# A change to a kernel

A Trainium2 kernel in raw Bass for eight cores. Each change is traced through the code before it is run; then its result is given, and at the end why.

## The inputs

From the reference program:

~~~python
D_MODEL = 1024
BATCH = 1
SEQ = 2048
DEPTH = 1
CHUNK = 64
N_MIXERS = 4
EXPAND = 2
D_INNER = EXPAND * D_MODEL
EPS = 1e-6
CONV_K = 31
FOX_HEAD_DIM = 128
FOX_HEADS = D_INNER // FOX_HEAD_DIM
QUERY_BLOCK = 128
GLA_HEADS = 4
GLA_KEY_DIM = D_INNER // 2
GLA_DK = GLA_KEY_DIM // GLA_HEADS
GLA_DV = D_INNER // GLA_HEADS
GLA_GATE_RANK = 16
GLA_GATE_NORM = 16.0
LRU_CONV_K = 4
LRU_BLOCKS = 16
LRU_BLOCK_W = D_INNER // LRU_BLOCKS
LRU_C = 8.0
kernel_name = "hybrid_interleaved_conv_fox_gla_rglru"
_drawn_inputs = setup_inputs
def setup_inputs(seed: int = 0) -> dict:
    key = jax.random.key(seed)
    ks = iter(jax.random.split(key, 40))
    f32 = jnp.float32
    def nrm(shape, scale):
        return jax.random.normal(next(ks), shape, f32) * scale
    def gain(shape):
        return 1.0 + nrm(shape, 0.01)
    n0, n1, n2, n3 = _count(0), _count(1), _count(2), _count(3)
    E, D = D_INNER, D_MODEL
    a0 = jax.random.uniform(next(ks), (n3, E), f32, 0.9, 0.999)
    s = a0 ** (1.0 / LRU_C)
    lam = jnp.log(s) - jnp.log1p(-s)
    return {
        "x": nrm((BATCH, SEQ, D), 1.0),
        "norm_g": gain((DEPTH, D)),
        "final_g": gain((D,)),
        "conv_w_in": nrm((n0, D, 3 * E), D ** -0.5),
        "conv_w_dw": nrm((n0, CONV_K, E), CONV_K ** -0.5),
        "conv_b_dw": nrm((n0, E), 0.02),
        "conv_ln_g": gain((n0, E)),
        "conv_ln_b": nrm((n0, E), 0.02),
        "conv_w_out": nrm((n0, E, D), E ** -0.5),
        "fox_w_in": nrm((n1, D, 4 * E + FOX_HEADS), D ** -0.5),
        "fox_b_f": 2.0 + nrm((n1, FOX_HEADS), 0.5),
        "fox_w_out": nrm((n1, E, D), E ** -0.5),
        "gla_w_in": nrm((n2, D, 2 * GLA_KEY_DIM + 2 * E), D ** -0.5),
        "gla_w_g1": nrm((n2, D, GLA_GATE_RANK), D ** -0.5),
        "gla_w_g2": nrm((n2, GLA_GATE_RANK, GLA_KEY_DIM), GLA_GATE_RANK ** -0.5),
        "gla_b_g": nrm((n2, GLA_KEY_DIM), 0.02),
        "gla_gn_g": gain((n2, GLA_DV)),
        "gla_w_out": nrm((n2, E, D), E ** -0.5),
        "lru_w_in": nrm((n3, D, 2 * E), D ** -0.5),
        "lru_w_conv": nrm((n3, LRU_CONV_K, E), LRU_CONV_K ** -0.5),
        "lru_b_conv": nrm((n3, E), 0.02),
        "lru_w_a": nrm((n3, LRU_BLOCKS, LRU_BLOCK_W, LRU_BLOCK_W), LRU_BLOCK_W ** -0.5),
        "lru_b_a": nrm((n3, E), 0.02),
        "lru_w_x": nrm((n3, LRU_BLOCKS, LRU_BLOCK_W, LRU_BLOCK_W), LRU_BLOCK_W ** -0.5),
        "lru_b_x": nrm((n3, E), 0.02),
        "lru_lam": lam,
        "lru_w_out": nrm((n3, E, D), E ** -0.5),
    }
def setup_inputs(seed=0):
    import zlib
    import numpy as np
    out = dict(_drawn_inputs(seed))
    spreads = {}
    factors = {'norm_g': 24.663,
     'final_g': 200.0,
     'conv_b_dw': 46.43,
     'conv_ln_g': 200.0,
     'conv_ln_b': 129.333}
    for name, (base, spread) in spreads.items():
        noise = np.random.default_rng([zlib.crc32(name.encode()), seed]).standard_normal(out[name].shape)
        drawn = base * np.exp(spread * noise) if base else spread * noise
        out[name] = __import__('jax').numpy.asarray(drawn.astype(out[name].dtype))
    for name, factor in factors.items():
        out[name] = (out[name] * factor).astype(out[name].dtype)
    return out
~~~

## The kernel

This version passes the check below.

~~~python
from contextlib import ExitStack
import concourse.bass as bass
from concourse import mybir
CORES = 8
P = 128
SEQ = 2048
D = 1024
E = 2048
TAPS = 31
EPS = 1e-6
BLOCKS = E // P
PAIRS = BLOCKS // 2
KD = D // P
TOK = SEQ // CORES
TILES = TOK // P
PAD = 32
T = PAD + TOK
FIRST = PAD - (TAPS - 1)
X_PIECES = 4
KX = KD // X_PIECES
XC = 96
X_COLS = T // XC
BANK = 512
PART_A, PART_B, PART_G = 0, 1, 2
GATES_AFTER_PAIR = (0, 1, 1, 1, 1, 1, 1, 1)
FULL_CHUNKS = (0,)
FULL_GATES = tuple(range(6, 16))
ACT_TAPS = 14
DVE_TAPS = TAPS - ACT_TAPS
ADDS = ACT_TAPS // 2
ACT_STEP, DVE_STEP = 3.3, 3.3
LOOK = 3
RAW, SPLIT, PROD, PACC, SQ, UBANKS = 6, 7, 4, 6, 4, 4
POOL_LO = tuple(range(SPLIT))
POOL_LO_FIRST = 3
SHIFT_PAIRS = 2
CENTER_PAIRS = 3
MERGE_AT = 8
Y_GROUPS = [(0, 1), (1, 2)] + [(c, c + 2) for c in range(2, BLOCKS, 2)]
LAST_K = 4
def chunk_order():
    order, gates = [], iter(range(BLOCKS))
    for p in range(PAIRS):
        for blk in (2 * p, 2 * p + 1):
            order += [(PART_B, blk), (PART_A, blk)]
        order += [(PART_G, next(gates)) for _ in range(GATES_AFTER_PAIR[p])]
    return order + [(PART_G, blk) for blk in gates]
ORDER = chunk_order()
N_IN = len(ORDER)
N_ALL = N_IN + BLOCKS
AT = {chunk: i for i, chunk in enumerate(ORDER)}
FULL = [i < N_IN and (i in FULL_CHUNKS or ORDER[i][0] == PART_G and ORDER[i][1] in FULL_GATES) for i in range(N_ALL)]
RAW_GATES = sum(GATES_AFTER_PAIR[:PAIRS - 1])
def nth_split(i):
    return i - sum(FULL[:i])
SPLIT_CHUNKS = [i for i in range(N_ALL) if not FULL[i]]
EARLY = SPLIT_CHUNKS[nth_split(N_IN) + SPLIT - 1] + 1
def lo_on_pool(i):
    return i >= N_IN and i - N_IN in POOL_LO
def nth_lo(i):
    return sum(lo_on_pool(j) == lo_on_pool(i) for j in SPLIT_CHUNKS if j < i)
TAP, MERGE, CENTER = "tap", "merge", "center"
def conv_order():
    order = []
    for p in range(PAIRS):
        for n in range(2 * DVE_TAPS):
            order.append((TAP, p, n // 2, n % 2))
            if p and n == MERGE_AT:
                order += [(MERGE, p - 1, 0, side) for side in range(2)]
            if p == CENTER_PAIRS and n > MERGE_AT and (n - MERGE_AT) % 3 == 0 and (n - MERGE_AT) // 3 <= CENTER_PAIRS:
                order.append((CENTER, (n - MERGE_AT) // 3 - 1, 0, 0))
    return order + [(MERGE, PAIRS - 1, 0, side) for side in range(2)]
CONV = conv_order()
CONV_AT = {step: n for n, step in enumerate(CONV)}
def paced(count, budget, ready, fixed, cost):
    done, until, left = 0, [], 0.0
    for step in range(N_IN):
        left = min(left, 0.0) + budget - fixed(step)
        while done < count and left > 0 and ready(done) <= step:
            done, left = done + 1, left - cost
        until.append(done)
    return until
def split_next(step):
    return not FULL[step + LOOK] and not lo_on_pool(step + LOOK)
ACT_UNTIL = paced(2 * ACT_TAPS * PAIRS, ACT_STEP, lambda n: AT[PART_A, 2 * (n // (2 * ACT_TAPS)) + 1] + 2,
                  lambda i: 0.95 * (not FULL[i + LOOK]) + 0.28 * (ORDER[i][0] != PART_A), 0.41)
def dve_ready(n):
    what, p, _, _ = CONV[n]
    if what == MERGE:
        return next((i + 2 for i in range(N_IN) if ACT_UNTIL[i] >= 2 * ACT_TAPS * (p + 1)), N_IN)
    return AT[PART_A, 2 * p + 1] + 1
DVE_UNTIL = paced(len(CONV), DVE_STEP, dve_ready,
                  lambda i: 1.14 * split_next(i) + 0.37 * (ORDER[i][0] == PART_A), 0.40)
def step_of(n):
    return next((i for i in range(N_IN) if DVE_UNTIL[i] > n), N_IN)
def centered_at(p):
    return CONV_AT[(CENTER, p, 0, 0) if p < CENTER_PAIRS else (MERGE, p, 0, 1)]
SHIFT_STEP = step_of(CONV_AT[MERGE, SHIFT_PAIRS - 1, 0, 1]) + 1
SQUARE_STEP = [max(step_of(centered_at(p)) + 1, step_of(centered_at(0)) + 1 + p) for p in range(PAIRS)]
SUM_STEP = [step + 1 for step in SQUARE_STEP]
assert SHIFT_STEP + 2 <= step_of(CONV_AT[TAP, CENTER_PAIRS, 0, 0]) < N_IN
def conv_block_kernel(nc, xT, x_rows, ident_in, vec_in, w_dw, final_g, w_in, w_out, out):
    f32, f32r = mybir.dt.float32, mybir.dt.float32r
    ALU, ACT = mybir.AluOpType, mybir.ActivationFunctionType
    ctx = ExitStack()
    with ctx:
        base = 16512
        used = [base]
        def place(name, cols, dtype, at=None):
            if at is None:
                at = used[0]
                used[0] = at + 4 * cols
            return nc.alloc_sbuf_tensor_at(name, [P, cols], dtype, offset=at)
        act_at = used[0]
        x_sb = place("x_sb", KD * T, f32)
        h = place("h", KD * T, f32)
        h_hi = place("h_hi", KD * T, f32r)
        h_lo = place("h_lo", KD * T, f32r)
        w_raw = place("w_raw", RAW * D, f32)
        w_hi = place("w_hi", SPLIT * D, f32r)
        w_lo = place("w_lo", SPLIT * D, f32r)
        v_at = used[0]
        v = place("v", BLOCKS * T, f32)
        sig = place("sig", 2 * T, f32)
        prod_at = used[0]
        prod = place("prod", PROD * 2 * TOK, f32)
        pacc = place("pacc", PACC * 2 * TOK, f32)
        c_at = used[0]
        conv = place("conv", BLOCKS * TOK, f32)
        gate = place("gate", BLOCKS * TOK, f32)
        ident = place("ident", P, f32)
        wdw = place("wdw", BLOCKS * TAPS, f32)
        vec = place("vec", 3 * BLOCKS + KD, f32)
        ones = place("ones", P, f32)
        ones_e = place("ones_e", P, f32)
        ones_s = place("ones_s", P, f32)
        shift = place("shift", TOK, f32)
        msq = place("msq", TOK, f32)
        diag = place("diag", X_COLS * XC, f32)
        stat = place("stat", 64, f32)
        assert used[0] <= 229344, used[0]
        x_sq = place("x_sq", KD * T, f32, c_at)
        x_sum = place("x_sum", T, f32, prod_at)
        y_hi = place("y_hi", BLOCKS * TOK, f32r, act_at)
        y_lo = place("y_lo", BLOCKS * TOK, f32r, act_at + 4 * BLOCKS * TOK)
        rows = place("rows", TILES * D, f32, v_at)
        fin_g = place("fin_g", D, f32, v_at + 4 * TILES * D)
        sq = place("sq", SQ * 2 * TOK, f32)
        var_bc = place("var_bc", TOK, f32)
        assert used[0] <= 229344, used[0]
        bdw, lng, lnb, nrm = vec[:, 0:16], vec[:, 16:32], vec[:, 32:48], vec[:, 48:56]
        half4, x_eps, x_r = stat[:, 0:4], stat[0:XC, 4:4 + X_COLS], stat[0:XC, 8:8 + X_COLS]
        v_var, v_eps, v_r = stat[:, 24:24 + TILES], stat[:, 12:12 + TILES], stat[:, 14:14 + TILES]
        row_ss, row_eps, row_r = stat[:, 16:20], stat[:, 20:22], stat[:, 22:24]
        u = [ctx.enter_context(nc.psum_tensor(f"u{n}", [P, BANK], f32)) for n in range(UBANKS)]
        acc = [ctx.enter_context(nc.psum_tensor(f"acc{n}", [P, BANK], f32)) for n in range(2)]
        bc_ps = ctx.enter_context(nc.psum_tensor("bc_ps", [P, BANK], f32))
        col_ps = ctx.enter_context(nc.psum_tensor("col_ps", [P, BANK], f32))
        def part(t, n, size):
            return t[:, n * size:(n + 1) * size]
        def hk(t, k, lo=FIRST):
            return t[:, k * T + lo:(k + 1) * T]
        def stationary(t, i, k):
            at = (nth_split(i) % SPLIT) * D + k * P
            return t[:, at:at + P]
        def tap(c, k):
            return v[:, c * T + FIRST + k:c * T + FIRST + k + TOK]
        def weight(c, k):
            return wdw[:, c * TAPS + k:c * TAPS + k + 1]
        def blocks_in(t, g):
            lo, hi = Y_GROUPS[g]
            return t[:, lo * TOK:hi * TOK]
        def blocks_of(t):
            return t.rearrange("p (c t) -> p c t", t=TOK)
        def over(ps, n):
            return ps.unsqueeze(1).broadcast_to([P, n, TOK])
        def sem(name):
            return ctx.enter_context(nc.semaphore(name))
        vec_in_sem, ident_loaded, wdw_in, fin_in = sem("vec_in"), sem("ident_in"), sem("wdw_in"), sem("fin_in")
        x_in = [sem(f"x_in{n}") for n in range(X_PIECES)]
        w_in_sem = [sem(f"w_in{n}") for n in range(RAW)]
        rows_in, rows_out = [sem(f"rows_in{n}") for n in range(TILES)], sem("rows_out")
        const_set, x_squared, x_added, x_col = sem("const_set"), sem("x_squared"), sem("x_added"), sem("x_col")
        x_eps_set, x_rstd, x_diag, x_bc = sem("x_eps_set"), sem("x_rstd"), sem("x_diag"), sem("x_bc")
        x_gained, h_set, h_hi_set, h_lo_set = sem("x_gained"), sem("h_set"), sem("h_hi_set"), sem("h_lo_set")
        hi_set, lo_set, lo_set_pool, mm_done = sem("hi_set"), sem("lo_set"), sem("lo_set_pool"), sem("mm_done")
        sig_ready, v_ready, gate_ready, raw_silu = sem("sig_ready"), sem("v_ready"), sem("gate_ready"), sem("raw_silu")
        prod_ready, pool_added, tap_done = sem("prod_ready"), sem("pool_added"), sem("tap_done")
        conv_done, shift_bc, shift_set, centered = sem("conv_done"), sem("shift_bc"), sem("shift_set"), sem("centered")
        squared, square_used, mean_sq = sem("squared"), sem("square_used"), sem("mean_sq")
        var_set, var_col = sem("var_set"), sem("var_col")
        v_eps_set, v_rstd, v_diag, v_bc = sem("v_eps_set"), sem("v_rstd"), sem("v_diag"), sem("v_bc")
        mean_off, scaled, swished, gated = sem("mean_off"), sem("scaled"), sem("swished"), sem("gated")
        y_hi_set, y_lo_set, out_done = sem("y_hi_set"), sem("y_lo_set"), sem("out_done")
        fin_scaled, summed, row_sq = sem("fin_scaled"), sem("summed"), sem("row_sq")
        row_eps_set, row_rstd, row_done = sem("row_eps_set"), sem("row_rstd"), sem("row_done")
        def wait_loaded(eng, i):
            eng.wait_ge(w_in_sem[i % RAW], 16 * (i // RAW + 1))
        def wait_lo(eng, i):
            eng.wait_ge(lo_set_pool if lo_on_pool(i) else lo_set, nth_lo(i) + 1)
        def wait_used(eng, i):
            eng.wait_ge(mm_done, i + 1)
        def wait_drained(eng, i):
            kind, blk = ORDER[i]
            eng.wait_ge({PART_A: v_ready, PART_B: sig_ready, PART_G: gate_ready}[kind], blk + 1)
        def free_split_slot(eng, i):
            n = nth_split(i)
            if n >= SPLIT:
                wait_used(eng, SPLIT_CHUNKS[n - SPLIT])
        def adds_through(p, j, side):
            return 2 * ADDS * p + 2 * (j - 1) + side + 1
        def taps_through(p, j, side):
            return 2 * DVE_TAPS * p + 2 * j + side + 1
        def wait_centered(eng, p):
            if p < CENTER_PAIRS:
                eng.wait_ge(centered, p + 1)
            else:
                eng.wait_ge(conv_done, 2 * p + 2)
        block = ctx.enter_context(nc.Block())
        @block.sync
        def _(sp):
            def load_w(i):
                if i >= RAW:
                    wait_used(sp, i - RAW) if FULL[i - RAW] else wait_lo(sp, i - RAW)
                if i < N_IN:
                    kind, blk = ORDER[i]
                    src = w_in[kind * BLOCKS + blk]
                else:
                    src = w_out[i - N_IN]
                sp.dma_start(part(w_raw, i % RAW, D), src).then_inc(w_in_sem[i % RAW], 16)
            sp.dma_start(vec[:, :], vec_in).then_inc(vec_in_sem, 16)
            for n in range(X_PIECES):
                sp.dma_start(part(x_sb, n, KX * T), xT[n]).then_inc(x_in[n], 16)
            load_w(0)
            sp.dma_start(ident[:, :], ident_in).then_inc(ident_loaded, 16)
            load_w(1)
            sp.dma_start(wdw[:, :], w_dw).then_inc(wdw_in, 16)
            for i in range(2, N_ALL - LAST_K):
                load_w(i)
            sp.wait_ge(conv_done, BLOCKS)
            sp.dma_start(fin_g[:, :], final_g.partition_broadcast(P)).then_inc(fin_in, 16)
            for t in range(TILES):
                sp.dma_start(part(rows, t, D), x_rows[t * P:(t + 1) * P, :]).then_inc(rows_in[t], 16)
            for i in range(N_ALL - LAST_K, N_ALL):
                load_w(i)
            for t in range(TILES):
                for b in range(2):
                    sp.wait_ge(row_done, 2 * t + b + 1)
                    sp.dma_start(out[t * P:(t + 1) * P, b * BANK:(b + 1) * BANK],
                                 part(rows, 2 * t + b, BANK)).then_inc(rows_out, 16)
            sp.wait_ge(rows_out, 2 * TILES * 16)
        @block.scalar
        def _(act):
            def make_hi(i):
                if FULL[i]:
                    return
                wait_loaded(act, i)
                free_split_slot(act, i)
                nc.scalar.activation(part(w_hi, nth_split(i) % SPLIT, D), part(w_raw, i % RAW, D), ACT.Copy)\
                  .then_inc(hi_set, 1)
            def drain(i):
                kind, blk = ORDER[i]
                if kind == PART_A:
                    return
                act.wait_ge(mm_done, i + 1)
                if kind == PART_B:
                    if blk >= 2:
                        act.wait_ge(v_ready, blk - 1)
                    nc.scalar.activation(part(sig, blk % 2, T)[:, FIRST:T], u[i % UBANKS][:, FIRST:T], ACT.Sigmoid)\
                      .then_inc(sig_ready, 1)
                else:
                    nc.scalar.activation(part(gate, blk, TOK), u[i % UBANKS][:, 0:TOK],
                                         ACT.Copy if blk < RAW_GATES else ACT.Silu).then_inc(gate_ready, 1)
            def products(lo, hi):
                for r in range(lo, hi):
                    p, n = r // (2 * ACT_TAPS), r % (2 * ACT_TAPS)
                    j, s, side = n // 4, n % 4 // 2, n % 2
                    c, k = 2 * p + s, 2 * j + side
                    if k == 0:
                        act.wait_ge(v_ready, c + 1)
                        if c >= PACC:
                            act.wait_ge(conv_done, c - PACC + 1)
                    if j == 0:
                        dst = part(pacc, c % PACC, 2 * TOK)
                    else:
                        fill = 2 * (ADDS - 1) * p + 2 * (j - 1) + s
                        if side == 0 and fill >= PROD:
                            p0, n0 = (fill - PROD) // (2 * (ADDS - 1)), (fill - PROD) % (2 * (ADDS - 1))
                            act.wait_ge(pool_added, adds_through(p0, n0 // 2 + 1, n0 % 2))
                        dst = part(prod, fill % PROD, 2 * TOK)
                    dst = dst[:, side * TOK:(side + 1) * TOK]
                    if k == 0:
                        nc.scalar.activation(dst, tap(c, k), ACT.Identity, scale=weight(c, k), bias=bdw[:, c:c + 1])\
                          .then_inc(prod_ready, 1)
                    else:
                        nc.scalar.activation(dst, tap(c, k), ACT.Copy, scale=weight(c, k)).then_inc(prod_ready, 1)
            def square(p):
                wait_centered(act, p)
                if p >= SQ:
                    act.wait_ge(square_used, p - SQ + 1)
                nc.scalar.activation(part(sq, p % SQ, 2 * TOK), part(conv, p, 2 * TOK), ACT.Square).then_inc(squared, 1)
            for n in range(X_PIECES):
                act.wait_ge(x_in[n], 16)
                nc.scalar.activation(part(x_sq, n, KX * T), part(x_sb, n, KX * T), ACT.Square).then_inc(x_squared, 1)
            for i in range(LOOK - 1):
                make_hi(i)
            for n in range(X_PIECES):
                act.wait_ge(h_set, n + 1)
                nc.scalar.activation(part(h_hi, n, KX * T), part(h, n, KX * T), ACT.Copy).then_inc(h_hi_set, 1)
            make_hi(LOOK - 1)
            act.wait_ge(wdw_in, 16)
            for i in range(N_IN):
                if i:
                    drain(i - 1)
                make_hi(i + LOOK)
                products(ACT_UNTIL[i - 1] if i else 0, ACT_UNTIL[i])
                if i == SHIFT_STEP + 1:
                    act.wait_ge(shift_bc, 1)
                    nc.scalar.activation(shift[:, :], bc_ps[:, 0:TOK], ACT.Copy).then_inc(shift_set, 1)
                for p in range(PAIRS):
                    if SQUARE_STEP[p] == i:
                        square(p)
            drain(N_IN - 1)
            products(ACT_UNTIL[N_IN - 1], 2 * ACT_TAPS * PAIRS)
            for p in range(PAIRS - 1):
                if SQUARE_STEP[p] >= N_IN:
                    square(p)
            for i in range(N_IN + LOOK, EARLY):
                make_hi(i)
            act.wait_ge(gate_ready, RAW_GATES)
            nc.scalar.activation(gate[:, 0:RAW_GATES * TOK], gate[:, 0:RAW_GATES * TOK], ACT.Silu).then_inc(raw_silu, 1)
            square(PAIRS - 1)
            act.wait_ge(square_used, PAIRS)
            nc.scalar.activation(msq[:, :], bc_ps[:, 0:TOK], ACT.Square).then_inc(mean_sq, 1)
            def swish(g):
                act.wait_ge(scaled, g + 1)
                for c in range(*Y_GROUPS[g]):
                    nc.scalar.activation(part(conv, c, TOK), part(conv, c, TOK), ACT.Silu,
                                         scale=lng[:, c:c + 1], bias=lnb[:, c:c + 1]).then_inc(swished, 1)
            def split_y(g):
                act.wait_ge(gated, g + 1)
                if g == 0:
                    wait_used(act, N_IN - 1)
                nc.scalar.activation(blocks_in(y_hi, g), blocks_in(conv, g), ACT.Copy).then_inc(y_hi_set, 1)
            swish(0)
            for g in range(len(Y_GROUPS)):
                if g + 1 < len(Y_GROUPS):
                    swish(g + 1)
                split_y(g)
                if g >= 2 and EARLY + g - 2 < N_ALL:
                    make_hi(EARLY + g - 2)
            for i in range(EARLY + len(Y_GROUPS) - 2, N_ALL):
                make_hi(i)
            for t in range(TILES):
                for b in range(2):
                    act.wait_ge(summed, 2 * t + b + 1)
                    nc.scalar.activation(u[2 * t + b][:, :], part(rows, 2 * t + b, BANK), ACT.Square,
                                         accum_out=row_ss[:, 2 * t + b:2 * t + b + 1]).then_inc(row_sq, 1)
        @block.vector
        def _(dve):
            def make_lo(i):
                if FULL[i] or lo_on_pool(i):
                    return
                dve.wait_ge(hi_set, nth_split(i) + 1)
                slot = nth_split(i) % SPLIT
                nc.vector.tensor_tensor(part(w_lo, slot, D), part(w_raw, i % RAW, D),
                                        part(w_hi, slot, D).bitcast(f32), ALU.subtract).then_inc(lo_set, 1)
            def glu(i):
                kind, blk = ORDER[i]
                if kind != PART_A:
                    return
                dve.wait_ge(mm_done, i + 1)
                dve.wait_ge(sig_ready, blk + 1)
                nc.vector.tensor_tensor(part(v, blk, T)[:, FIRST:T], u[i % UBANKS][:, FIRST:T],
                                        part(sig, blk % 2, T)[:, FIRST:T], ALU.mult).then_inc(v_ready, 1)
            def conv_steps(lo, hi):
                for what, p, j, side in CONV[lo:hi]:
                    c = 2 * p + side
                    if what == TAP:
                        conv_tap(p, j, side, c)
                    elif what == MERGE:
                        dve.wait_ge(pool_added, adds_through(p, ADDS, side))
                        dve.wait_ge(tap_done, taps_through(p, DVE_TAPS - 1, side))
                        nc.vector.tensor_tensor(part(conv, c, TOK), part(conv, c, TOK),
                                                part(pacc, c % PACC, 2 * TOK)[:, 0:TOK], ALU.add).then_inc(conv_done, 1)
                    else:
                        dve.wait_ge(shift_set, 1)
                        dve.wait_ge(conv_done, 2 * p + 2)
                        piece = blocks_of(part(conv, p, 2 * TOK))
                        nc.vector.tensor_tensor(piece, piece, over(shift[:, :], 2), ALU.subtract).then_inc(centered, 1)
            def conv_tap(p, j, side, c):
                a, k = acc[side][:, 0:TOK], ACT_TAPS + j
                if j:
                    dve.wait_ge(tap_done, taps_through(p, j - 1, side))
                else:
                    dve.wait_ge(v_ready, c + 1)
                    if p:
                        dve.wait_ge(tap_done, taps_through(p - 1, DVE_TAPS - 1, side))
                if j == 0 and p < CENTER_PAIRS:
                    nc.vector.tensor_scalar(a, tap(c, k), weight(c, k), None, op0=ALU.mult).then_inc(tap_done, 1)
                elif j == 0:
                    dve.wait_ge(shift_set, 1)
                    nc.vector.scalar_tensor_tensor(out=a, in0=tap(c, k), scalar=weight(c, k), in1=shift[:, :],
                                                   op0=ALU.mult, op1=ALU.subtract).then_inc(tap_done, 1)
                else:
                    nc.vector.scalar_tensor_tensor(out=a if j < DVE_TAPS - 1 else part(conv, c, TOK), in0=tap(c, k),
                                                   scalar=weight(c, k), in1=a, op0=ALU.mult, op1=ALU.add)\
                      .then_inc(tap_done, 1)
            nc.vector.memset(half4, -0.5).then_inc(const_set, 1)
            nc.vector.memset(ones[:, :], 1.0).then_inc(const_set, 1)
            nc.vector.memset(ones_e[:, :], 1.0 / E).then_inc(const_set, 1)
            nc.vector.memset(ones_s[:, :], 1.0 / (2 * P * SHIFT_PAIRS)).then_inc(const_set, 1)
            for n in range(1, X_PIECES):
                dve.wait_ge(x_squared, n + 1)
                if n > 1:
                    dve.wait_ge(x_added, n - 1)
                nc.vector.tensor_tensor(part(x_sq, 0, KX * T), part(x_sq, 0, KX * T), part(x_sq, n, KX * T), ALU.add)\
                  .then_inc(x_added, 1)
            dve.wait_ge(x_added, X_PIECES - 1)
            nc.vector.tensor_tensor(x_sum[:, :], x_sq[:, 0:T], x_sq[:, T:2 * T], ALU.add).then_inc(x_added, 1)
            dve.wait_ge(x_col, 1)
            nc.vector.tensor_scalar(x_eps, col_ps[0:XC, 0:X_COLS], 1.0 / D, EPS, op0=ALU.mult, op1=ALU.add)\
              .then_inc(x_eps_set, 1)
            dve.wait_ge(ident_loaded, 16)
            dve.wait_ge(x_rstd, 1)
            for n in range(X_COLS):
                nc.vector.tensor_scalar(diag[0:XC, n * XC:(n + 1) * XC], ident[0:XC, 0:XC], x_r[:, n:n + 1], None,
                                        op0=ALU.mult).then_inc(x_diag, 1)
            make_lo(0)
            make_lo(1)
            dve.wait_ge(x_bc, 1)
            for n in range(X_PIECES + 1):
                if n < X_PIECES:
                    dve.wait_ge(x_gained, KX * (n + 1))
                    piece = part(h, n, KX * T).rearrange("p (k t) -> p k t", t=T)
                    nc.vector.tensor_tensor(piece, piece, bc_ps[:, 0:T].unsqueeze(1).broadcast_to([P, KX, T]), ALU.mult)\
                      .then_inc(h_set, 1)
                if n:
                    dve.wait_ge(h_hi_set, n)
                    nc.vector.tensor_tensor(part(h_lo, n - 1, KX * T), part(h, n - 1, KX * T),
                                            part(h_hi, n - 1, KX * T).bitcast(f32), ALU.subtract).then_inc(h_lo_set, 1)
            for i in range(2, LOOK):
                make_lo(i)
            dve.wait_ge(wdw_in, 16)
            for i in range(N_IN):
                if i:
                    glu(i - 1)
                make_lo(i + LOOK)
                conv_steps(DVE_UNTIL[i - 1] if i else 0, DVE_UNTIL[i])
            conv_steps(DVE_UNTIL[N_IN - 1], len(CONV))
            dve.wait_ge(mean_sq, 1)
            nc.vector.tensor_tensor(var_bc[:, :], col_ps[:, 0:TOK], msq[:, :], ALU.subtract).then_inc(var_set, 1)
            dve.wait_ge(var_set, 1)
            for t in range(TILES):
                nc.vector.scalar_tensor_tensor(out=diag[:, t * P:(t + 1) * P], in0=var_bc[:, t * P:(t + 1) * P], scalar=1.0,
                                               in1=ident[:, :], op0=ALU.mult, op1=ALU.mult,
                                               accum_out=v_var[:, t:t + 1]).then_inc(var_col, 1)
            dve.wait_ge(var_col, TILES)
            nc.vector.tensor_scalar(v_eps, v_var, EPS, None, op0=ALU.add).then_inc(v_eps_set, 1)
            dve.wait_ge(v_rstd, 1)
            for t in range(TILES):
                nc.vector.tensor_scalar(diag[:, t * P:(t + 1) * P], ident[:, :], v_r[:, t:t + 1], None, op0=ALU.mult)\
                  .then_inc(v_diag, 1)
            def take_mean_off(g):
                piece, n = blocks_of(blocks_in(conv, g)), Y_GROUPS[g][1] - Y_GROUPS[g][0]
                nc.vector.tensor_tensor(piece, piece, over(bc_ps[:, 0:TOK], n), ALU.subtract).then_inc(mean_off, 1)
            def scale(g):
                piece, n = blocks_of(blocks_in(conv, g)), Y_GROUPS[g][1] - Y_GROUPS[g][0]
                dve.wait_ge(mean_off, g + 1)
                nc.vector.tensor_tensor(piece, piece, over(col_ps[:, 0:TOK], n), ALU.mult).then_inc(scaled, 1)
            def apply_gate(g):
                hi = Y_GROUPS[g][1]
                dve.wait_ge(swished, hi)
                dve.wait_ge(raw_silu, 1)
                dve.wait_ge(gate_ready, max(hi, RAW_GATES))
                nc.vector.tensor_tensor(blocks_in(conv, g), blocks_in(conv, g), blocks_in(gate, g), ALU.mult)\
                  .then_inc(gated, 1)
            def split_y(g):
                dve.wait_ge(y_hi_set, g + 1)
                nc.vector.tensor_tensor(blocks_in(y_lo, g), blocks_in(conv, g), blocks_in(y_hi, g).bitcast(f32),
                                        ALU.subtract).then_inc(y_lo_set, 1)
            for g in range(4):
                take_mean_off(g)
            dve.wait_ge(v_bc, 1)
            scale(0)
            scale(1)
            for g in range(len(Y_GROUPS)):
                apply_gate(g)
                if g + 2 < len(Y_GROUPS):
                    if g + 4 < len(Y_GROUPS):
                        take_mean_off(g + 4)
                    scale(g + 2)
                split_y(g)
                if g >= 2 and EARLY + g - 2 < N_ALL:
                    make_lo(EARLY + g - 2)
            for i in range(EARLY + len(Y_GROUPS) - 2, N_ALL):
                make_lo(i)
            dve.wait_ge(fin_in, 16)
            nc.vector.tensor_scalar(fin_g[:, :], fin_g[:, :], float(D) ** 0.5, None, op0=ALU.mult).then_inc(fin_scaled, 1)
            for t in range(TILES):
                dve.wait_ge(rows_in[t], 16)
                for b in range(2):
                    dve.wait_ge(out_done, 2 * t + b + 1)
                    nc.vector.tensor_tensor(part(rows, 2 * t + b, BANK), u[2 * t + b][:, :], part(rows, 2 * t + b, BANK),
                                            ALU.add).then_inc(summed, 1)
                dve.wait_ge(row_sq, 2 * t + 2)
                nc.vector.tensor_scalar(row_eps[:, t:t + 1], row_ss[:, 2 * t:2 * t + 1], row_ss[:, 2 * t + 1:2 * t + 2],
                                        float(D) * EPS, op0=ALU.add, op1=ALU.add).then_inc(row_eps_set, 1)
                dve.wait_ge(row_rstd, t + 1)
                dve.wait_ge(fin_scaled, 1)
                for b in range(2):
                    half = part(rows, 2 * t + b, BANK)
                    nc.vector.scalar_tensor_tensor(out=half, in0=half, scalar=row_r[:, t:t + 1],
                                                   in1=part(fin_g, b, BANK), op0=ALU.mult, op1=ALU.mult)\
                      .then_inc(row_done, 1)
        @block.gpsimd
        def _(pool):
            pool.wait_ge(vec_in_sem, 16)
            for k in range(KD):
                if k % KX == 0:
                    pool.wait_ge(x_in[k // KX], 16)
                nc.gpsimd.tensor_scalar(part(h, k, T), part(x_sb, k, T), nrm[:, k:k + 1], 1.0,
                                        op0=ALU.mult, op1=ALU.mult).then_inc(x_gained, 1)
            pool.wait_ge(const_set, 1)
            pool.wait_ge(x_eps_set, 1)
            nc.gpsimd.tensor_tensor(x_r, x_eps, half4[0:XC, 0:X_COLS], ALU.pow).then_inc(x_rstd, 1)
            for p in range(PAIRS):
                for j in range(1, ADDS):
                    for side in range(2):
                        total = part(pacc, (2 * p + side) % PACC, 2 * TOK)
                        pool.wait_ge(prod_ready, 2 * ACT_TAPS * p + 4 * j + 2 * side + 2)
                        if j > 1:
                            pool.wait_ge(pool_added, adds_through(p, j - 1, side))
                        fill = 2 * (ADDS - 1) * p + 2 * (j - 1) + side
                        nc.gpsimd.tensor_tensor(total, total, part(prod, fill % PROD, 2 * TOK), ALU.add)\
                          .then_inc(pool_added, 1)
                for side in range(2):
                    total = part(pacc, (2 * p + side) % PACC, 2 * TOK)
                    pool.wait_ge(pool_added, adds_through(p, ADDS - 1, side))
                    nc.gpsimd.tensor_tensor(total[:, 0:TOK], total[:, 0:TOK], total[:, TOK:2 * TOK], ALU.add)\
                      .then_inc(pool_added, 1)
            def make_lo(i):
                slot = nth_split(i) % SPLIT
                pool.wait_ge(hi_set, nth_split(i) + 1)
                nc.gpsimd.tensor_tensor(part(w_lo, slot, D), part(w_raw, i % RAW, D),
                                        part(w_hi, slot, D).bitcast(f32), ALU.subtract).then_inc(lo_set_pool, 1)
            for k in POOL_LO[:POOL_LO_FIRST]:
                make_lo(N_IN + k)
            pool.wait_ge(v_eps_set, 1)
            nc.gpsimd.tensor_tensor(v_r, v_eps, half4[:, 0:TILES], ALU.pow).then_inc(v_rstd, 1)
            for k in POOL_LO[POOL_LO_FIRST:]:
                make_lo(N_IN + k)
            for t in range(TILES):
                pool.wait_ge(row_eps_set, t + 1)
                nc.gpsimd.tensor_tensor(row_r[:, t:t + 1], row_eps[:, t:t + 1], half4[:, 0:1], ALU.pow).then_inc(row_rstd, 1)
        @block.tensor
        def _(pe):
            pe.wait_ge(const_set, 4)
            pe.wait_ge(x_added, X_PIECES)
            for n in range(X_COLS):
                last = nc.tensor.matmul(col_ps[0:XC, n:n + 1], x_sum[:, n * XC:(n + 1) * XC], ones[:, 0:1],
                                        start=True, stop=True)
            last.then_inc(x_col, 1)
            pe.wait_ge(x_diag, X_COLS)
            for n in range(X_COLS):
                last = nc.tensor.matmul(bc_ps[:, n * XC:(n + 1) * XC], ones[0:XC, :], diag[0:XC, n * XC:(n + 1) * XC],
                                        start=True, stop=True)
            last.then_inc(x_bc, 1)
            def project(i):
                lo = PAD if ORDER[i][0] == PART_G else FIRST
                to = u[i % UBANKS][:, 0:TOK] if lo == PAD else u[i % UBANKS][:, FIRST:T]
                if i >= UBANKS:
                    wait_drained(pe, i - UBANKS)
                if FULL[i]:
                    wait_loaded(pe, i)
                    for k in range(KD):
                        if i == 0 and k % KX == 0:
                            pe.wait_ge(h_set, k // KX + 1)
                        at = (i % RAW) * D + k * P
                        last = nc.tensor.matmul(to, w_raw[:, at:at + P], hk(h, k, lo), start=k == 0, stop=k == KD - 1)
                else:
                    wait_lo(pe, i)
                    for k in range(KD):
                        if i == SPLIT_CHUNKS[0] and k % KX == 0:
                            pe.wait_ge(h_lo_set, k // KX + 1)
                        for n, (w, hp) in enumerate(((w_hi, h_hi), (w_hi, h_lo), (w_lo, h_hi))):
                            last = nc.tensor.matmul(to, stationary(w, i, k), hk(hp, k, lo),
                                                    start=k == 0 and n == 0, stop=k == KD - 1 and n == 2)
                last.then_inc(mm_done, 1)
            def sum_for_shift():
                for c in range(2 * SHIFT_PAIRS):
                    pe.wait_ge(conv_done, c + 1)
                    last = nc.tensor.matmul(bc_ps[:, 0:TOK], ones_s[:, :], part(conv, c, TOK),
                                            start=c == 0, stop=c == 2 * SHIFT_PAIRS - 1)
                last.then_inc(shift_bc, 1)
            def add_sums(p):
                wait_centered(pe, p)
                if p == 0:
                    pe.wait_ge(shift_set, 1)
                for side in range(2):
                    nc.tensor.matmul(bc_ps[:, 0:TOK], ones_e[:, :], part(conv, 2 * p + side, TOK),
                                     start=p == 0 and side == 0, stop=p == PAIRS - 1 and side == 1)
                pe.wait_ge(squared, p + 1)
                for side in range(2):
                    last = nc.tensor.matmul(col_ps[:, 0:TOK], ones_e[:, :], part(sq, 2 * (p % SQ) + side, TOK),
                                            start=p == 0 and side == 0, stop=p == PAIRS - 1 and side == 1)
                last.then_inc(square_used, 1)
            for i in range(N_IN):
                project(i)
                if i == SHIFT_STEP:
                    sum_for_shift()
                for p in range(PAIRS):
                    if SUM_STEP[p] == i:
                        add_sums(p)
            for p in range(PAIRS):
                if SUM_STEP[p] >= N_IN:
                    add_sums(p)
            pe.wait_ge(v_diag, TILES)
            for t in range(TILES):
                last = nc.tensor.matmul(col_ps[:, t * P:(t + 1) * P], ones[:, :], diag[:, t * P:(t + 1) * P],
                                        start=True, stop=True)
            last.then_inc(v_bc, 1)
            def wait_y(k):
                pe.wait_ge(y_lo_set, next(g for g, (lo, hi) in enumerate(Y_GROUPS) if k < hi) + 1)
            def out_step(k, t, b, last_k):
                i = N_IN + k
                for n, (yp, w) in enumerate(((y_hi, w_hi), (y_lo, w_hi), (y_hi, w_lo))):
                    at = (nth_split(i) % SPLIT) * D + b * BANK
                    last = nc.tensor.matmul(u[2 * t + b][:, :], yp[:, k * TOK + t * P:k * TOK + (t + 1) * P],
                                            w[:, at:at + BANK], start=k == 0 and n == 0, stop=last_k and n == 2)
                return last
            for i in range(N_IN - UBANKS, N_IN):
                wait_drained(pe, i)
            for k in range(BLOCKS - LAST_K):
                wait_lo(pe, N_IN + k)
                wait_y(k)
                for t in range(TILES):
                    for b in range(2):
                        last = out_step(k, t, b, False)
                last.then_inc(mm_done, 1)
            for t in range(TILES):
                for b in range(2):
                    for k in range(BLOCKS - LAST_K, BLOCKS):
                        if t == 0 and b == 0:
                            wait_lo(pe, N_IN + k)
                            wait_y(k)
                        last = out_step(k, t, b, k == BLOCKS - 1)
                    last.then_inc(out_done, 1)
def kernel(**inputs):
    import numpy as np
    import concourse.bacc as bacc
    from concourse import mybir as mb
    from concourse.bass_utils import run_bass_kernel_spmd
    def arr(name):
        return np.asarray(inputs[name])
    def by_partition(a):
        return np.ascontiguousarray(a.reshape(-1, P).T)
    x = arr("x")
    tokens = x.reshape(SEQ, D)
    padded = np.concatenate([np.zeros((PAD, D), tokens.dtype), tokens])
    shared = {
        "ident": np.eye(P, dtype=np.float32),
        "vec": np.ascontiguousarray(np.concatenate(
            [by_partition(arr("conv_b_dw")[0]), by_partition(arr("conv_ln_g")[0]),
             by_partition(arr("conv_ln_b")[0]), by_partition(arr("norm_g")[0])], axis=1)),
        "w_dw": np.ascontiguousarray(
            arr("conv_w_dw")[0].reshape(TAPS, BLOCKS, P).transpose(2, 1, 0).reshape(P, BLOCKS * TAPS)),
        "final_g": np.ascontiguousarray(arr("final_g")),
        "w_in": np.ascontiguousarray(
            arr("conv_w_in")[0].reshape(KD, P, 3 * BLOCKS, P).transpose(2, 1, 0, 3).reshape(3 * BLOCKS, P, KD * P)),
        "w_out": np.ascontiguousarray(arr("conv_w_out")[0].reshape(BLOCKS, P, D)),
    }
    in_maps = []
    for core in range(CORES):
        mine = padded[core * TOK:core * TOK + T]
        in_maps.append({
            "xT": np.ascontiguousarray(
                mine.reshape(T, X_PIECES, KX, P).transpose(1, 3, 2, 0).reshape(X_PIECES, P, KX * T)),
            "x_rows": np.ascontiguousarray(tokens[core * TOK:(core + 1) * TOK]), **shared})
    nc = bacc.Bacc("TRN2", target_bir_lowering=False, num_devices=1)
    names = ("xT", "x_rows", "ident", "vec", "w_dw", "final_g", "w_in", "w_out")
    args = [nc.dram_tensor(f"{n}_dram", in_maps[0][n].shape, mb.dt.from_np(in_maps[0][n].dtype),
                           kind="ExternalInput").ap() for n in names]
    out = nc.dram_tensor("out_dram", (TOK, D), mb.dt.float32, kind="ExternalOutput").ap()
    conv_block_kernel(nc, *args, out)
    r = run_bass_kernel_spmd(nc, [{f"{n}_dram": m[n] for n in names} for m in in_maps], core_ids=list(range(CORES)))
    return np.concatenate([r.results[core]["out_dram"] for core in range(CORES)]).reshape(x.shape)
~~~

## The check

Each version is built for the chip and then run in the instruction-level simulator with its race detector on. The run must end, and the outputs must be finite and agree with the reference within bounds. A version can fail by a data race, a semaphore race, a deadlock, NaN or inf, wrong values, a read of memory that it has not written, or a refusal by the build. The simulator fills memory that was never written with NaN and refuses most reads of bytes that still belong to an earlier tile.

## Change 1, to the kernel above

~~~diff
--- before.py
+++ after.py
@@ -134,7 +134,6 @@
         ones = place("ones", P, f32)
         ones_e = place("ones_e", P, f32)
         ones_s = place("ones_s", P, f32)
-        shift = place("shift", TOK, f32)
         msq = place("msq", TOK, f32)
         diag = place("diag", X_COLS * XC, f32)
         stat = place("stat", 64, f32)
@@ -156,6 +155,7 @@
         acc = [ctx.enter_context(nc.psum_tensor(f"acc{n}", [P, BANK], f32)) for n in range(2)]
         bc_ps = ctx.enter_context(nc.psum_tensor("bc_ps", [P, BANK], f32))
         col_ps = ctx.enter_context(nc.psum_tensor("col_ps", [P, BANK], f32))
+        shift = bc_ps[:, TOK:2 * TOK]
         def part(t, n, size):
             return t[:, n * size:(n + 1) * size]
         def hk(t, k, lo=FIRST):
@@ -316,7 +316,7 @@
                 products(ACT_UNTIL[i - 1] if i else 0, ACT_UNTIL[i])
                 if i == SHIFT_STEP + 1:
                     act.wait_ge(shift_bc, 1)
-                    nc.scalar.activation(shift[:, :], bc_ps[:, 0:TOK], ACT.Copy).then_inc(shift_set, 1)
+                    nc.scalar.activation(shift, bc_ps[:, 0:TOK], ACT.Copy).then_inc(shift_set, 1)
                 for p in range(PAIRS):
                     if SQUARE_STEP[p] == i:
                         square(p)
@@ -332,6 +332,11 @@
             square(PAIRS - 1)
             act.wait_ge(square_used, PAIRS)
             nc.scalar.activation(msq[:, :], bc_ps[:, 0:TOK], ACT.Square).then_inc(mean_sq, 1)
+            act.wait_ge(var_col, TILES)
+            act.wait_ge(v_rstd, 1)
+            for t in range(TILES):
+                nc.scalar.activation(diag[:, t * P:(t + 1) * P], ident[:, :], ACT.Copy, scale=v_r[:, t:t + 1])\
+                  .then_inc(v_diag, 1)
             def swish(g):
                 act.wait_ge(scaled, g + 1)
                 for c in range(*Y_GROUPS[g]):
@@ -381,29 +386,31 @@
                     elif what == MERGE:
                         dve.wait_ge(pool_added, adds_through(p, ADDS, side))
                         dve.wait_ge(tap_done, taps_through(p, DVE_TAPS - 1, side))
-                        nc.vector.tensor_tensor(part(conv, c, TOK), part(conv, c, TOK),
+                        nc.vector.tensor_tensor(part(conv, c, TOK), dve_sum(p, side),
                                                 part(pacc, c % PACC, 2 * TOK)[:, 0:TOK], ALU.add).then_inc(conv_done, 1)
                     else:
                         dve.wait_ge(shift_set, 1)
                         dve.wait_ge(conv_done, 2 * p + 2)
                         piece = blocks_of(part(conv, p, 2 * TOK))
-                        nc.vector.tensor_tensor(piece, piece, over(shift[:, :], 2), ALU.subtract).then_inc(centered, 1)
+                        nc.vector.tensor_tensor(piece, piece, over(shift, 2), ALU.subtract).then_inc(centered, 1)
+            def dve_sum(p, side):
+                return part(acc[side], p % 2, TOK)
             def conv_tap(p, j, side, c):
-                a, k = acc[side][:, 0:TOK], ACT_TAPS + j
+                a, k = dve_sum(p, side), ACT_TAPS + j
                 if j:
                     dve.wait_ge(tap_done, taps_through(p, j - 1, side))
                 else:
                     dve.wait_ge(v_ready, c + 1)
-                    if p:
-                        dve.wait_ge(tap_done, taps_through(p - 1, DVE_TAPS - 1, side))
+                    if p > 1:
+                        dve.wait_ge(conv_done, 2 * (p - 2) + side + 1)
                 if j == 0 and p < CENTER_PAIRS:
                     nc.vector.tensor_scalar(a, tap(c, k), weight(c, k), None, op0=ALU.mult).then_inc(tap_done, 1)
                 elif j == 0:
                     dve.wait_ge(shift_set, 1)
-                    nc.vector.scalar_tensor_tensor(out=a, in0=tap(c, k), scalar=weight(c, k), in1=shift[:, :],
+                    nc.vector.scalar_tensor_tensor(out=a, in0=tap(c, k), scalar=weight(c, k), in1=shift,
                                                    op0=ALU.mult, op1=ALU.subtract).then_inc(tap_done, 1)
                 else:
-                    nc.vector.scalar_tensor_tensor(out=a if j < DVE_TAPS - 1 else part(conv, c, TOK), in0=tap(c, k),
+                    nc.vector.scalar_tensor_tensor(out=a, in0=tap(c, k),
                                                    scalar=weight(c, k), in1=a, op0=ALU.mult, op1=ALU.add)\
                       .then_inc(tap_done, 1)
             nc.vector.memset(half4, -0.5).then_inc(const_set, 1)
@@ -457,10 +464,6 @@
                                                accum_out=v_var[:, t:t + 1]).then_inc(var_col, 1)
             dve.wait_ge(var_col, TILES)
             nc.vector.tensor_scalar(v_eps, v_var, EPS, None, op0=ALU.add).then_inc(v_eps_set, 1)
-            dve.wait_ge(v_rstd, 1)
-            for t in range(TILES):
-                nc.vector.tensor_scalar(diag[:, t * P:(t + 1) * P], ident[:, :], v_r[:, t:t + 1], None, op0=ALU.mult)\
-                  .then_inc(v_diag, 1)
             def take_mean_off(g):
                 piece, n = blocks_of(blocks_in(conv, g)), Y_GROUPS[g][1] - Y_GROUPS[g][0]
                 nc.vector.tensor_tensor(piece, piece, over(bc_ps[:, 0:TOK], n), ALU.subtract).then_inc(mean_off, 1)
~~~

### Trace

1. The diff, in order.
 - The SBUF `shift` (256 columns, 1 KiB per partition) is removed.
 - `shift = bc_ps[:, TOK:2 * TOK]`: columns 256–511 of the `bc_ps` bank.
 - ACT's shift copy now reads `bc_ps` 0–255 and writes `bc_ps` 256–511.
 - ACT gains waits on `var_col` and `v_rstd`, and two activations that write `diag` and increment `v_diag`.
 - MERGE reads `dve_sum(p, side)`, one 256-column half of `acc[side]`, in place of `conv`.
 - CENTER reads the PSUM `shift`.
 - `conv_tap` uses half `p % 2`; its wait on the previous pair's last tap becomes `conv_done` for p > 1; the first tap may read the PSUM `shift`; the last tap stays in PSUM.
 - DVE loses its `v_rstd` wait and its two `diag` writes.

2. Space and bounds. SBUF shrinks by 1024 bytes per partition. `shift` ends at column 512, exactly `BANK`. `part(acc[side], 1, 256)` is columns 256–511 of 512. All writes there are f32, so the 4-byte write rule holds.

3. Operand legality. The Trainium skill's PSUM page allows a VectorE instruction at most one tensor input from PSUM. MERGE has `acc` plus the SBUF `pacc`. CENTER has the SBUF `conv` plus `shift`. The first tap has `tap(c, k)` from SBUF plus `shift`; later taps have `tap` plus `a`. Each has one. GpSimd touches none of them.

4. Are the accumulator halves reused too early? Pair 0 uses half 0, pair 1 half 1, pair 2 half 0. Pair 2 side 0 waits `conv_done >= 2*(0)+0+1 = 1`, side 1 waits 2; merges increment in side order 0, 1. Pair 7 side 1 waits `2*5+1+1 = 12`, which is the merge of pair 5 side 1. Merge (p-1) sits after n = 8 of pair p, so merge (p-2) is in the list before pair p begins, and no wait points forward. Merge p waits `taps_through(p, 16, side) = 34p+32+side+1`, the last tap of that side. Taps of pair p meanwhile write the other half, on the same engine. The reuse is closed by the new `conv_done` wait.

5. Who writes `conv` before it is read? MERGE now writes it first, with `conv_done` incremented. CENTER waits `conv_done >= 2p+2`; `square` and `add_sums` go through `wait_centered`; `sum_for_shift` waits `c+1`. No reader uses `tap_done` to read `conv`. The old `x_sq` bytes under `conv` were last read by DVE for `x_sum`, whose `x_added` increment leads through PE, `x_col` and the later chain into v and the merges. This closes.

6. Can the moved `diag` work deadlock or race? ACT increments `mean_sq`, then waits `var_col >= 2`; DVE takes `mean_sq`, writes `var_bc`, then `diag` with `var_col`, then `v_eps_set`. Pool does three low parts first, whose `hi_set` comes from ACT's `make_hi` up to `EARLY`, earlier in ACT's program; then it gives `v_rstd`. ACT writes both `diag` pieces and `v_diag` reaches 2 for PE. DVE's old `diag` writes are covered by `var_col`. `ident` is covered through DVE's `ident_loaded` wait ahead of `var_col`. `v_r` is covered by `v_rstd`. No cycle appears.

7. Who writes `shift` columns before the first read? In the x phase PE writes `bc_ps` columns 0–287, so 256–287 overlap `shift`; DVE's `h` products read them, and `h_set` leads on to the projections, convolution and `shift_bc`. ACT's copy waits `shift_bc`, and readers wait `shift_set >= 1`. Column data is therefore ordered. The `start=True` matmul of `add_sums(0)` clears written-bits of the whole bank; the PSUM page says bits only, not data, so `shift` values would survive.

8. Bank use is the remaining question: does PE write `bc_ps` while DVE reads `shift` in the same bank? PE writes in `add_sums(p)`: two matmuls into `bc_ps[:, 0:TOK]`, all 128 partitions. DVE reads the bank in CENTER 0, 1, 2 and in every first tap for p >= 3. The PSUM page states that two engines in one bank and quadrant collide even at disjoint columns.

9. The first such pair by hand. The order list has pair 0 with 34 entries, pairs 1 and 2 with 36 each, so pair 3 starts at entry 106. Its n = 0..8 are 106–114, merges 115–116, n = 9..11 are 117–119, CENTER 0 is 120, CENTER 1 is 124, CENTER 2 is 128. Pair 3 ends at 144 and pair 4's first taps are 145 and 146.
 `add_sums(0)` does `wait_centered(pe, 0)`, that is `centered >= 1`, and `shift_set >= 1`. CENTER 0 alone meets the first. PE may then write `bc_ps`, while DVE's CENTER 1, `over(shift, 2)`, may be running or still to come.

10. Does another wait place CENTER 1 before that write? `SUM_STEP[0]` is `step_of(120) + 2`. Ahead of it, PE's `project(i)` waits `wait_drained(i - 4)` and, for split chunks, `wait_lo(i)`. DVE issues `glu(i-4)` and `make_lo(i)` in its step i-3, before that step's conv entries. With i = s+2, s being CENTER 0's step, these name DVE's step s-1, so they prove nothing about entry 124. Nor does DVE wait on PE for the sums: CENTER 1 itself waits only `shift_set` and `conv_done >= 4`, and the `mm_done` waits of `glu` ahead of it are for projections ahead of `add_sums(0)`. Neither direction is ordered.

11. Is this limited to one place? A middle trip: the first taps of pair 4 (entries 145, 146) wait `v_ready`, `conv_done` and `shift_set`; none concerns `add_sums(0..2)`, which hold `bc_ps` open. The last trip: pair 7's first taps against `add_sums(5)`. That sum waits `conv_done >= 12`, the merge of pair 5 inside pair 6; the taps of pair 7 come later on DVE with no wait on `square_used`. The same absence recurs. Before the change these reads were from SBUF, and `bc_ps` had no DVE reader until `mean_sq`.

12. Other places: ACT's shift copy reads and writes one bank on one engine, and `add_sums(0)` waits `shift_set`. The final `take_mean_off` follows `mean_sq`, after all PE sums in `bc_ps`. `acc` banks are touched by DVE alone.

13. Weighing: sums, accumulator halves and moved `diag` writes close. Left open is DVE reading `shift` from the `bc_ps` bank while `add_sums` writes it, with no semaphore between them in either direction, at several pairs. The values would stay right if the accesses happened to miss each other, but a race detector has no order to find. The forecast is a PSUM bank conflict, reported as a data race.

Verdict before the run: it fails with a data race (chance of passing: 8 in 100).

### Result

The version failed with a data race.

~~~text
PsumBankConflict: PSUM bank conflict (core 0): DVE READ(bc_ps) and the earlier PE WRITE(bc_ps) both use PSUM bank 6, partitions 0-31, and nothing orders them: the earlier instruction is PE instruction #716 and engine DVE is only synchronized with PE instructions through #666.
Prior Instruction I-2946 :  PE Matmult out=[dt.float32@bc_ps_set:[[512, 128], [1, 256]]] in=[dt.float32@conv_60_set+256:[[4096, 128], [1, 256]], dt.float32@ones_e_66_set:[[128, 128], [1, 128]]] start_tensor_calc=False stop_tensor_calc=False tile_size=(128, 128) tile_position=(0, 0) 
Current Instruction I-1299 : DVE TensorTensor wait:S[conv_done]>=4 out=[dt.float32@conv_60_set+512:[[4096, 128], [1, 512]]] in=[dt.float32@conv_60_set+512:[[4096, 128], [1, 512]], dt.float32@bc_ps_set+256:[[512, 128], [0, 2], [1, 256]]] op=AluOpType.subtract  update:S[centered]++1
~~~

## Trying a fix

Steps 8 to 10 found it: the waiting `conv_done>=4` read at `bc_ps_set+256` is CENTER 1, against the #716 sum from `conv_60_set+256`. PE writes six banks and both `acc` halves are full, so `shift` needs SBUF; added waits would bind DVE to PE's sums.

~~~diff
--- before.py
+++ after.py
@@ -135,4 +135,5 @@
         ones_e = place("ones_e", P, f32)
         ones_s = place("ones_s", P, f32)
+        shift = place("shift", TOK, f32)[:, :]
         msq = place("msq", TOK, f32)
         diag = place("diag", X_COLS * XC, f32)
@@ -156,5 +157,4 @@
         bc_ps = ctx.enter_context(nc.psum_tensor("bc_ps", [P, BANK], f32))
         col_ps = ctx.enter_context(nc.psum_tensor("col_ps", [P, BANK], f32))
-        shift = bc_ps[:, TOK:2 * TOK]
         def part(t, n, size):
             return t[:, n * size:(n + 1) * size]
~~~

CENTER and the first taps now read `shift` from SBUF behind `shift_set`, so DVE leaves `bc_ps` alone until `mean_sq`, after all sums. The 1024 bytes return SBUF to the passing kernel's total. The accumulator halves, the merges from PSUM and ACT's `diag` writes stay. A fault in that later ACT chain could still be hidden, but `var_col`, `v_rstd` and `v_diag` appear to order it fully. Chance of passing: 93 in 100.

The patched version passed the check.

The passing run confirms that with `shift` back in SBUF the accumulator halves and ACT's `diag` writes hold; the patched version was not run on a chip. The patch cures the fault without new waits, and gives up the PSUM `shift` and its 1024 bytes. "so `shift` needs SBUF" is too strong: where PE's sums go is a choice. "leaves `bc_ps` alone until `mean_sq`" overlooks DVE's `h` products.

## Why change 1 failed

The Trainium skill's PSUM page sets the rule: two engines must not access one bank and quadrant at once, even at disjoint columns. Before the change these DVE reads were of SBUF, so they could overlap PE's sums freely. Not run on a chip, but the page says overlapping accesses raise `PSUM_COLLISION` and colliding reads return wrong data, so a run on a chip can give wrong results.

The trace in hindsight. The trace's forecast was right. Steps 9 and 10 decided it, and both hold.

Step 11 is right about pair 7's first taps against `add_sums(5)`: after `glu(37)` no wait of DVE before those taps reaches that far into PE's stream, and the sum does not wait for the taps. Its middle trip is too wide. Pair 4's first taps fall in DVE's steps 32 and 33, where `make_lo(35)` (through ACT's wait in `drain(31)`) already puts `add_sums(0)` and `add_sums(1)` before entry 145, and `glu(32)` puts `add_sums(2)` before entry 146; only entry 145 against `add_sums(2)` stays open. Step 4 slips in "Taps of pair p meanwhile write the other half": beside merge p it is the taps of pair p+1 that do. Step 11 is false in "`bc_ps` had no DVE reader until `mean_sq`": step 7 itself has DVE's `h` products read `bc_ps[:, 0:T]` at the start.

Recounted and right: entries 106, 120, 124, 128, 144, 145; the `conv_done` values 1 and 12; 1024 bytes.

To carry over. When a buffer moves from SBUF into unused columns of a PSUM bank, list every other engine's accesses to any column of that bank in the buffer's 32-partition quadrants during the buffer's life, and find an order, direct or through other waits, between each of them and each access to the buffer by a different engine, since disjoint columns do not separate them.
